# A change to a kernel

A Trainium2 kernel in raw Bass. Each change is traced through the code before it is run; then its result is given, and at the end why.

## The inputs

From the reference program:

~~~python
D_MODEL = 1024
BATCH = 1
SEQ = 256
DEPTH = 1
HEAD_DIM = 64
FOX_HEADS = 8
SWA_HEADS = 8
SWA_KV_HEADS = 2
SWA_GROUP = SWA_HEADS // SWA_KV_HEADS
WINDOW = 128
Q_BLOCK = 128
ROPE_THETA = 10000.0
N_GROUPS = 8
EXPERTS_PER_GROUP = 8
N_EXPERTS = N_GROUPS * EXPERTS_PER_GROUP
TOP_K = 2
D_EXPERT = D_MODEL // 2
MOE_BLOCK = 128
EPS = 1e-6
FOX_W = FOX_HEADS * HEAD_DIM
SWA_W = SWA_HEADS * HEAD_DIM
SWA_KV_W = SWA_KV_HEADS * HEAD_DIM
IN_SPLITS = (FOX_W, FOX_W, FOX_W, FOX_HEADS, SWA_W, SWA_KV_W, SWA_KV_W, D_MODEL, D_MODEL)
N_IN = sum(IN_SPLITS)
SPLIT_POINTS = tuple(int(v) for v in np.cumsum(IN_SPLITS)[:-1])
DEPTH_2 = 2
N_MIXERS = 2
N_MIX_HEADS = 12
W_MIX = N_MIX_HEADS * HEAD_DIM
N_MEM_HEADS = 4
W_MEM = N_MEM_HEADS * HEAD_DIM
N_MEM = 256
GMLP_CHUNK = 128
MOBA_BLOCK = 256
MOBA_TOPK = 3
MOBA_Q_BLOCK = 64
D_FF = int(math.ceil(8 * D_MODEL / 3 / 256) * 256)
ALPHA = (2.0 * DEPTH_2) ** 0.25
BETA = (8.0 * DEPTH_2) ** -0.25
LN_EPS = 1e-5
def setup_inputs(seed=0):
    out = dict(first_inputs(seed))
    for name, value in second_inputs(seed + 1).items():
        if name != "x":
            out[name + "_2"] = value
    return out
def setup_inputs(seed=0):
    import zlib
    import numpy as np
    out = dict(_drawn_inputs(seed))
    spreads = {}
    factors = {'b_gate': 4.441,
     'attn_sinks': 3.377,
     'b_group': 3.717,
     'b_expert': 4.104,
     'a_ln_v_g_2': 94.012,
     'a_ln_v_b_2': 94.418,
     'a_b_s_2': 9.187,
     'mem_2': 2.851,
     'w_mem_kv_2': 2.765}
    for name, (base, spread) in spreads.items():
        noise = np.random.default_rng([zlib.crc32(name.encode()), seed]).standard_normal(out[name].shape)
        drawn = base * np.exp(spread * noise) if base else spread * noise
        out[name] = __import__('jax').numpy.asarray(drawn.astype(out[name].dtype))
    for name, factor in factors.items():
        out[name] = (out[name] * factor).astype(out[name].dtype)
    return out
~~~

## The kernel

This version passes the check below. Parts that the changes do not touch are left out, as marked.

~~~python
import math
import numpy as np
import concourse.bass as bass
from concourse import mybir
F32 = mybir.dt.float32
F32R = mybir.dt.float32r
I32 = mybir.dt.int32
U32 = mybir.dt.uint32
ALU = mybir.AluOpType
ACT = mybir.ActivationFunctionType
X = mybir.AxisListType.X
P = 128
D = 1024
S = 256
KT = D // P
NR = 6
NB = 3
CHUNK = 2112
NS = 6
ARENA = 45056
SLOT = 4096
CAP = 32
NQ = 16
NEG = -1e30
FAR = 8192.0
SCALE = 0.125
ALPHA = 4.0 ** 0.25
EPS = 1e-6
LN_EPS = 1e-5
DFF = 2816
WM = 768
class Engine:
    def __init__(self, eng, serial=False):
        self.eng = eng
        self.serial = serial
        self.sem = None
        self.n = 0
        self.seen = {}
    def count_on(self, sem):
        self.sem, self.n = sem, 0
    def need(self, *marks):
        for m in marks:
            if m is not None and self.seen.get(m[0].name, 0) < m[1]:
                self.eng.wait_ge(m[0], m[1])
                self.seen[m[0].name] = m[1]
    def mark(self, ins):
        self.n += 1
        ins.then_inc(self.sem, 1)
        return (self.sem, self.n)
    def __call__(self, waits, op, *a, **k):
        self.need(*waits)
        if self.serial and self.n:
            self.need((self.sem, self.n))
# ... lines 54 to 58 left out
        self.free = None
class Banks:
    def __init__(self, tensors):
        self.banks = [Bank(t) for t in tensors]
        self.at = 0
    def take(self, pe):
        for _ in self.banks:
            b = self.banks[self.at % len(self.banks)]
            self.at += 1
            if b.free != Bank.HELD:
                pe.need(b.free)
                b.free = Bank.HELD
                return b
        raise ValueError("no bank is free")
class Ring:
    def __init__(self, sp, views):
# ... lines 75 to 108 stand in the diff
    def __init__(self, ring, act, dve, pe, hi, lo, round_, minus):
        self.ring, self.act, self.dve, self.pe = ring, act, dve, pe
        self.hi, self.lo, self.round, self.minus = hi, lo, round_, minus
        self.freed = [None] * NB
    def start(self):
        self.above = self.split = self.at = self.done = 0
        self.ready = []
# ... lines 116 to 132 left out
    def get(self, cut):
        i = self.at
        self.at += 1
        self.ahead(self.done + NB)
        self.pe.need(self.ready[i])
        return cut(self.hi[i % NB]), cut(self.lo[i % NB])
    def release(self, mark):
        self.freed[self.done % NB] = mark
        self.done += 1
def build(nc, T):
    sp, act, dve, pe = (Engine(e) for e in (nc.sync, nc.scalar, nc.vector, nc.tensor))
    pool = Engine(nc.gpsimd, serial=True)
    mm, tr = nc.tensor.matmul, nc.tensor.transpose
    v, a, g = nc.vector, nc.scalar, nc.gpsimd
    def sem(name):
        return nc.alloc_semaphore(name)
    def phase(tag):
        for e, n in ((pe, "pe"), (act, "act"), (dve, "dve"), (pool, "pool")):
            e.count_on(sem(f"s_{tag}_{n}"))
            e.seen.clear()
        sp.seen.clear()
    def sb(name, cols, dt=F32, rows=P):
        return nc.alloc_sbuf_tensor(name, [rows, cols], dt)
    n_load = [0]
    def load(eng, dst, src, after=(), **k):
        n_load[0] += 1
        s = sem(f"s_load{n_load[0]}")
# ... lines 160 to 162 left out
    banks = Banks([nc.alloc_psum_tensor(f"bank{i}", [P, 512], F32) for i in range(8)])
    ident, ones = sb("ident", P), sb("ones", P)
    tri = sb("tri", 2 * P)
    tri_x = sb("tri_x", P)
    m_fox, m_swa = sb("m_fox", 2 * P), sb("m_swa", 2 * P)
    vec = sb("vec", P)
    x = sb("x", 2 * D)
    iota32, iota64 = sb("iota32", 32), sb("iota64", 64)
# ... lines 171 to 175 left out
    x3 = x[:, :].rearrange("p (t d) -> p t d", t=2)
# ... lines 177 to 180 left out
    def region(name, n, at=None, dt=F32):
# ... lines 182 to 193 left out
    def over(i):
        return [k for k in range(NR + 2 * NB) if k * CHUNK < (i + 1) * SLOT and (k + 1) * CHUNK > i * SLOT]
    ring = Ring(sp, raw)
    halves = Halves(ring, act, dve, pe, hi, lo, a.copy, v.tensor_tensor)
# ... lines 198 to 204 left out
    def whole(dst_of, src):
        def go(slot, s, semaphore):
            sp.eng.dma_start(dst_of(slot), s).then_inc(semaphore, 16)
# ... lines 208 to 212 left out
    def cols(w, at, n=S):
        return [whole(lambda t: by_cols(t, n), w[:, at:at + n].rearrange("(c p) n -> p c n", p=P))]
    def rows(w, c):
        return [whole(by_rows, w[c * P:(c + 2) * P, :].rearrange("(c p) n -> p c n", p=P))]
# ... lines 217 to 220 left out
    w_in = T["w_in"][0]
    chunks = [cols(w_in, S * i) for i in range(6)] + [cols(w_in, 1536, 264), cols(w_in, 1800), cols(w_in, 2056)]
# ... lines 223 to 229 stand in the diff
    hT = [region(f"hT{i}", KT * S, FREE if i == 0 else None, F32R) for i in range(2)]
    at = top[0]
    oT = [region(f"oT{i}", KT * S, at - 2 * KT * S if i == 0 else None, F32R) for i in range(2)]
    at = top[0]
# ... lines 234 to 240 left out
    gates = region("gates", 16 * S)
    at = top[0]
# ... lines 243 to 266 left out
    C_BG, C_MG, C_MB, C_FG, C_FB, C_FIN, C_ATTN = 0, 16, 32, 48, 64, 80, 88
# ... lines 268 to 270 left out
    sinkb = tiny(8)
# ... lines 272 to 312 left out
    def rms_scale(src, t, after, junk):
        ss, r1, r2 = tiny(1), tiny(1), tiny(1)
        m = act([after], a.activation, junk, src[:, t, :], ACT.Square, accum_out=ss)
        m = dve([m], v.tensor_scalar, r1, ss, 1.0 / D, EPS, ALU.mult, ALU.add)
        m = act([m], a.activation, r1, r1, ACT.Sqrt)
        return r2, dve([m], v.reciprocal, r2, r1)
    def turn(src, after, put):
        bs = [banks.take(pe) for _ in range(0, KT, 2)]
# ... lines 321 to 331 left out
        def __init__(self, dst, gain, after=None):
# ... lines 333 to 346 left out
        def __init__(self, dst, gain, off, tmp, midway=None):
# ... lines 348 to 392 left out
    def mm3(out, ah, al, bh, bl, start, stop):
        mm(out, ah, bl, start=start, stop=False)
        mm(out, ah, bh, start=False, stop=False)
        return mm(out, al, bh, start=False, stop=stop)
    def pair(t):
        return [w.rearrange("p (c s) -> p c s", s=S) for w in t]
    def across(src, src_marks, empty):
# ... lines 400 to 411 stand in the diff
    def down(src, src_marks, empty):
# ... lines 413 to 424 stand in the diff
    def keep(dst, marks, e=None, op=None):
        e, op = e or act, op or a.copy
        def empty(src, m):
            marks.append(e([m], op, dst, src))
            return marks[-1]
        return empty
    m_q, m_k, m_vf, m_p = [], [], [], []
    pj3, vf3 = (w.rearrange("p (t n) -> p t n", t=2) for w in (pj, vf))
# ... lines 433 to 443 left out
    wh, wl = halves.get(lambda t: by_cols(t, 264))
    sh, sl = pair(hT)
# ... lines 446 to 451 left out
        b.free = act([m], a.copy, pj3[:, t, 0:264], b.t[:, 0:264])
# ... lines 453 to 470 left out
        m2 = dve([m], v.tensor_scalar, ang[:, t * 32:(t + 1) * 32], inv, posf[:, t:t + 1], None, ALU.mult)
# ... lines 472 to 484 left out
    def forget_sums():
        b = banks.take(pe)
        pe.need(m_lf, c_mask)
        for r in (0, 32, 64, 96):
            mm(b.t[r:r + 8, 0:S], lf[:, 0:8], tri[:, :], start=True, stop=False)
            last = mm(b.t[r:r + 8, P:S], lf[:, 8:16], tri[:, 0:P], start=False, stop=True)
        m = pe.mark(last)
        marks = []
        for r in (0, 64):
            marks.append(act([m, c_ck], a.activation, cq[r:r + 8, :], b.t[r:r + 8, 0:S], ACT.Copy, scale=8.0))
            marks.append(dve([m, c_ck, marks[-1]], v.scalar_tensor_tensor, ckv[r + 32:r + 40],
                             b.t[r + 32:r + 40, 0:S].unsqueeze(1).broadcast_to([8, 8, S]), -8.0,
                             d8[r + 32:r + 40, :].unsqueeze(2).broadcast_to([8, 8, S]), ALU.mult, ALU.mult))
        b.free = marks[-1]
        return marks
    m_gate = []
    def gate(i):
        def empty(src, m):
            for h in range(2):
                n = 2 * i + h
                m_gate.append(act([m], a.activation, gates[:, n * S:(n + 1) * S], src[:, h * S:(h + 1) * S],
                                  ACT.Identity, bias=vec[:, C_BG + n:C_BG + n + 1]))
            return m_gate[-1]
        across(hT, m_hT, empty)
    rot3 = rot.rearrange("p (t n) -> p t n", t=2)
    m_rot = []
# ... lines 511 to 516 stand in the diff
        dve.need(m_sc, *m_p)
        dve.need(*m_rot)
# ... lines 519 to 521 left out
        m1 = dve([], v.tensor_tensor, tmp[3], hv[:, :, 0:32], si, ALU.mult)
        for at, i, j, op in ((0, 0, 1, ALU.subtract), (32, 2, 3, ALU.add)):
            qo = rot3[:, t, 0:512].rearrange("p (g k d) -> p k g d", g=4, k=2)[:, :, :, at:at + 32]
            ko = rot3[:, t, 512:640].rearrange("p (k d) -> p k d", k=2)[:, :, at:at + 32]
            for k in range(2):
                dve([m1], v.tensor_tensor, qo[:, k], tmp[i][:, 4 * k:4 * k + 4], tmp[j][:, 4 * k:4 * k + 4], op)
# ... lines 528 to 534 stand in the diff
        pe.need(m_rot[t])
        for i in range(4):
            last = tr(b.t[:, i * P:(i + 1) * P], rot3[:, t, i * P:(i + 1) * P], ident[:, :])
        m = pe.mark(last)
        b.free = act([m], a.copy, qsT.rearrange("p (g s) -> p g s", g=4)[:, :, t * P:(t + 1) * P],
                     b.t[:, :].rearrange("p (g s) -> p g s", g=4))
# ... lines 541 to 543 left out
        last = tr(b.t[:, t * P:(t + 1) * P], rot3[:, t, 512:640], ident[:, :])
    m = pe.mark(last)
    b.free = act([m], a.copy, ksT, b.t[:, 0:S])
    m_qs.append(b.free)
    def by_parity(n):
        return [list(range(0, n, 2)), list(range(1, n, 2))]
# ... lines 550 to 554 left out
    class Job:
        def __init__(self, heads, qt, nkt, rows_of, score, value, mask, ready, put, sinks=None):
            self.heads, self.qt, self.nkt, self.width = heads, qt, nkt, P * nkt
            self.score, self.value, self.mask, self.ready, self.put, self.sinks = score, value, mask, ready, put, sinks
            self.nm, self.sm, self.rc = tiny(heads), tiny(heads), tiny(heads)
            per = 512 // self.width
# ... lines 561 to 574 stand in the diff
                parts = [job.score(hs[i], job.qt, w) for _, hs in pair]
                for k in range(len(parts[0])):
                    for b, part in zip(bs, parts):
# ... lines 578 to 580 left out
        def soften(u, b, m):
            job, hs = units[u]
# ... lines 583 to 586 left out
            nm = job.nm[:, pick]
# ... lines 588 to 591 left out
            else:
                src = p3
                m = dve([m, m_pt.get(u - 4)], v.scalar_tensor_tensor, p3, s3, SCALE,
                        job.mask.unsqueeze(1).broadcast_to([P, nh, w]), ALU.mult, ALU.add)
                b.free = m
# ... lines 597 to 602 stand in the diff
                        scale=SCALE if job.mask is None else 1.0, accum_out=job.sm[:, h:h + 1])
# ... lines 604 to 609 stand in the diff
            b = banks.take(pe)
            pe.need(m_p[u])
# ... lines 612 to 615 left out
        def values(u):
            job, hs = units[u]
            pe.need(m_pt[u])
            for i, h in enumerate(hs):
# ... lines 620 to 623 left out
                for kt in range(job.nkt):
                    at = i * job.width + kt * P
                    last = mm(o, buf.pt[u % 2][:, at:at + P], job.value(h, kt), start=(kt == 0), stop=(kt == job.nkt - 1))
            m = buf.pt_free[u % 2] = pe.mark(last)
            if hs is job.last:
# ... lines 629 to 637 stand in the diff
                    n = buf.n_o % 2
                    buf.n_o += 1
                    o = buf.o[n][:, 0:nh * 64]
# ... lines 641 to 645 left out
        def outputs():
            while done:
                job, h0, nh, n, o, mo = done.pop(0)
                b = banks.take(pe)
                pe.need(mo)
                for i in range(nh // 2):
# ... lines 652 to 669 stand in the diff
        outputs()
    def put_o(first, dst, marks, after=()):
        h3, l3 = pair(dst)
        def put(h0, nh, qt, src, m):
# ... lines 674 to 678 left out
    buf = Buffers(pb, ptb, osb2)
    qT3, kT3, qs3 = (w.rearrange("p (c s) -> p c s", s=S) for w in (qT, kT, qsT))
    m_o = []
# ... lines 682 to 687 left out
    def swa_score(h, qt, width):
        r = rows64(h // 4)
        return [(qs3[r, h % 4, qt * P:(qt + 1) * P], ksT[r, 0:width])]
    pe.need(*m_vf)
# ... lines 692 to 699 stand in the diff
        wh, wl = halves.get(by_four)
        for j in range(0, 4, 2):
            b = banks.take(pe)
            for h in range(2):
                n = slice((j + h) * P, (j + h + 1) * P)
                for c in range(4):
                    last = mm3(b.t[:, h * S:(h + 1) * S], wh[:, c, n], wl[:, c, n], oh3[:, 4 * k + c, :],
                               ol3[:, 4 * k + c, :], c == 0, c == 3)
# ... lines 708 to 717 stand in the diff
    def swa_part(at, src, m):
        gs = gates[:, 8 * S:][:, at]
        m1 = dve([m] + m_f, v.tensor_tensor, gs, gs, src, ALU.mult)
        m2 = dve([m1], v.tensor_tensor, gs, gs, gates[:, at], ALU.add)
        h, l = (z[:, at] for z in mT)
# ... lines 723 to 751 stand in the diff
        bs = [banks.take(pe) for _ in range(4)]
        for c in order:
            m = onto(bs, src, marks[c:c + 2], c, c == order[0], c == order[-1])
        return bs, m
    bs, m = project(mT, m_mT, (0, 2, 4, 6))
    m_x = []
# ... lines 758 to 764 stand in the diff
    def up_chunk(w, q, c):
        src = w[4 * q:4 * q + 4].rearrange("e (p c r) n -> p e c (r n)", c=4, r=2)[:, :, c, :]
# ... lines 767 to 776 left out
    old = [(e.sem, e.n) for e in (pe, act, dve)]
    xr = region("xr", 2 * D, FREE)
    h2T = region("h2T", KT * S)
    sel = [region(f"sel{i}", S) for i in range(2)]
    gsel = [region(f"gsel{i}", S) for i in range(2)]
    gselT = [region(f"gselT{i}", S) for i in range(2)]
    xT_e = [region(f"xe{i}", KT * P) for i in range(2)]
    sil, gp, gT = region("sil", 512), region("gp", 512), region("gT", 512)
    ys = [region(f"ys{i}", D) for i in range(2)]
# ... lines 786 to 795 left out
    xr4 = xr.rearrange("p (t k n) -> p t k n", t=2, k=8)
    ring_m = Ring(sp, big)
    freed = ring.freed + [[m] for m in halves.freed + halves.freed]
    ring_m.freed = [[m for k in over(i) for m in freed[k]] for i in range(NS)]
    ring_m.plan([sem(f"s_m_ring{i}") for i in range(NS)], moe_chunks)
# ... lines 801 to 813 left out
        last = mm(b.t[0:72, 0:S], wr3[:, c, :], h2T3[:, c, :], start=(c == 0), stop=(c == KT - 1))
# ... lines 815 to 820 left out
        last = tr(b.t[:, t * 72:(t + 1) * 72], lt[:, t * P:(t + 1) * P], ident[0:72, 0:72])
    m = pe.mark(last)
    for t in range(2):
        r, mr = r_x[t]
# ... lines 825 to 828 left out
    Am, A3 = both(0, 128)
    Gm, G3 = both(128, 128)
    pos, pos3 = both(256, 128)
    off = rr[:, 384:512]
    tmp, tmp3 = both(512, 128)
    pick, ga = rr[:, 640:896], rr[:, 896:1152]
    _, top3 = both(1152, 16)
    _, sh3 = both(1168, 16)
    eg, eg3 = both(1184, 16)
    _, oh3 = both(1200, 16)
    es, es3 = both(1216, 16)
    _, top3e = both(1232, 16)
    gif, se, dif, e2 = (rr[:, 1248 + 2 * i:1250 + 2 * i] for i in range(4))
    _, tif3 = both(1256, 4)
# ... lines 843 to 864 left out
    md = dve([], v.tensor_tensor, dif, top3e[:, :, 1], top3e[:, :, 0], ALU.subtract)
    md = act([md], a.activation, e2, dif, ACT.Exp)
# ... lines 867 to 871 left out
    pick4, ga4 = (w.rearrange("p (t k e) -> p t k e", t=2, k=2) for w in (pick, ga))
# ... lines 873 to 882 left out
    for t in range(2):
        dve([], v.tensor_scalar, xr4[:, t].rearrange("p k n -> p n k"), x3[:, t, :].rearrange("p (n k) -> p n k", k=8),
            r_x[t][0], None, ALU.mult)
    md = dve([md, m_se], v.scalar_tensor_tensor, gt3[:, :, 0], e2, 1.0, se, ALU.add, ALU.mult)
# ... lines 887 to 903 stand in the diff
    n_rounds = nc.values_load(rounds[0:1, 0:1], min_val=1, max_val=nr,
# ... lines 905 to 910 stand in the diff
        with nc.sync.If(rnd > 0):
            for i in range(NS):
                for go, src in ring_m.chunks[i]:
# ... lines 914 to 957 stand in the diff
            for t in range(2):
                for h in range(2):
                    b = banks.take(pe)
                    m = pe.mark(mm(b.t[:, :], gselT[n][:, t * P:(t + 1) * P], ys[n][:, h * 512:(h + 1) * 512],
                                   start=True, stop=True))
                    xs = x3[:, t, h * 512:(h + 1) * 512]
                    acc[2 * t + h] = b.free = dve([m, acc[2 * t + h]], v.tensor_tensor, xs, b.t[:, :], xs, ALU.add)
            gT_free[n] = y_free[n] = m
        def memory(layer):
# ... lines 967 to 976 left out
            for t in range(2):
                for c in range(KT):
                    last = mm(b.t[:, t * S:(t + 1) * S], memT3[:, c, t * P:(t + 1) * P], w[:, c, S:2 * S],
                              start=(c == 0), stop=(c == KT - 1))
# ... lines 981 to 990 stand in the diff
            xe = xT_e[n].rearrange("p (k n) -> p k n", k=8)
            h1, h3 = banks.take(pe), banks.take(pe)
            pe.need(*m_xe[q])
# ... lines 994 to 1005 left out
            x_free[n] = m
            ms = h1.free = act([m, s_free], a.activation, sil, h1.t[:, :], ACT.Silu)
# ... lines 1008 to 1015 stand in the diff
                last = tr(b.t[:, r * P:(r + 1) * P], gp[:, r * P:(r + 1) * P], ident[:, :])
            g_free = pe.mark(last)
            m = b.free = act([g_free, gt_free], a.copy, gT, b.t[:, :])
# ... lines 1019 to 1035 left out
            for r in range(4):
# ... lines 1037 to 1040 left out
                                  w[:, e, h * 512:(h + 1) * 512], start=(r == 0), stop=(r == 3))
                m = gt_free = pe.mark(last)
                ring_m.release(m)
# ... lines 1044 to 1051 stand in the diff
        for s in ring_m.sems + [e.sem for e in (pe, act, dve, pool)]:
            g.sem_clear(s)
        nc.all_engine_barrier()
# ... lines 1055 to 1074 stand in the diff
    qmT = region("qmT", 2 * S)
    at = top[0]
# ... lines 1077 to 1080 left out
    at = top[0]
# ... lines 1082 to 1084 left out
    uT, vg, vh = region("uT", 6 * S), region("vg", 2 * WM), region("vh", 2 * WM)
# ... lines 1086 to 1091 left out
    z3 = zb.rearrange("p (t d) -> p t d", t=2)
    buf = Buffers(pb, ptb, osb2)
    l_gf = load(act, gb[0], T["final_norm"].partition_broadcast(P))
    l_lv = [load(act, lvg, T["a_ln_v_g_2"][0].partition_broadcast(P)),
# ... lines 1096 to 1103 stand in the diff
    z_free = [m_T[-1], m_res[0], m_res[1]]
    l_bs = [load(sp, bsb[64 * k:64 * k + 64, :].rearrange("p (c t) -> p c t", c=6),
                 T["a_b_s_2"][0].rearrange("(c k) t -> k c t", k=2)[k].partition_broadcast(64), z_free)
            for k in range(2)]
    def gains(gain, bias, after):
        return [load(sp, w, v_.partition_broadcast(P), after) for w, v_ in zip(gb, (gain, bias))]
    def normed(bs, m_bs, m_res, l_gb, c_g, c_b, out=None):
        l_g, l_b = l_gb
        marks = []
        for t in range(2):
            st, ag, r1, r2 = tiny(12), tiny(2), tiny(1), tiny(1)
# ... lines 1115 to 1121 stand in the diff
            m = dve([m], v.tensor_scalar, r1, ag[:, 1:2], LN_EPS, None, ALU.add)
            m = act([m], a.activation, r1, r1, ACT.Sqrt)
# ... lines 1124 to 1127 left out
            else:
                m2 = dve([l_g], v.scalar_tensor_tensor, z3[:, t, :], z3[:, t, :], ag[:, 0:1], gb[0], ALU.subtract,
# ... lines 1130 to 1133 left out
        m_T = turn(lambda t, c: z3[:, t, c * P:(c + 1) * P], marks, Split(xT, c_g, c_b, wb))
# ... lines 1135 to 1139 left out
    def mem_jobs(layer, m_qm, marks, after):
        km3 = kmem[:, layer * 512:(layer + 1) * 512].rearrange("p (c s) -> p c s", s=S)
        vm3 = vmem[:, layer * 512:(layer + 1) * 512].rearrange("p (t n) -> p t n", t=2)
        qm3 = qmT.rearrange("p (c s) -> p c s", s=S)
# ... lines 1144 to 1150 stand in the diff
        bs = [banks.take(pe) for _ in range(4)]
        sg_free, f_free, m_f = [None, None], [None, None], {}
        for i in range(n_f + 1):
            if i < n_f:
# ... lines 1155 to 1164 left out
                across(xT, m_T, times)
                if i == n_f - 1:
                    warm(ACT.Sqrt)
# ... lines 1168 to 1174 stand in the diff
    def gelu(dst, marks):
        def empty(src, m):
            marks.append(act([m], a.activation, dst, src, ACT.Gelu_apprx_tanh))
            return marks[-1]
# ... lines 1179 to 1193 stand in the diff
        m = dve([m], v.reciprocal, r2, r1)
# ... lines 1195 to 1202 stand in the diff
        b = banks.take(pe)
        b4 = b.t[:, :].rearrange("p (c t s) -> p c t s", c=2, t=2)
# ... lines 1205 to 1212 left out
        at = slice((i // 2) * S, (i // 2 + 2) * S)
        w = vg[:, at]
        bias = bsb[:, i // 2 * P:(i // 2 + 2) * P].rearrange("p (c s) -> p c s", c=2)
        for c in range(2):
            m1 = b.free = dve([m] + l_bs, v.tensor_tensor, w[:, c * S:(c + 1) * S].rearrange("p (t s) -> p t s", t=2),
                              b4[:, c], bias[:, c:c + 1, :].broadcast_to([P, 2, P]), ALU.add)
        m1 = dve([m1] + m_u, v.tensor_tensor, w, w, uT[:, at], ALU.mult)
# ... lines 1220 to 1226 stand in the diff
    m_T, m_res, z_free = normed(bs, m, m_res, l_gb, C_FG, C_FB)
    m_q, m_k, m_vb, m_qm = [], [], [], []
# ... lines 1229 to 1231 left out
    def heads4(i):
        at = slice(2 * i * S, (2 * i + 2) * S)
        return [lambda: across(xT, m_T, keep(qb[:, at], m_q)), lambda: across(xT, m_T, keep(kb[:, at], m_k)),
                lambda: (act.need(*z_free), down(xT, m_T, keep(vb3[:, :, i * S:(i + 1) * S], m_vb)))]
    def moba_jobs(i, marks):
        def score(h, qt, width):
            r = rows64(h % 2)
            return [(qb3[r, 2 * i + h // 2, qt * P:(qt + 1) * P], kb3[r, 2 * i + h // 2, 0:width])]
        def value(h, kt):
# ... lines 1241 to 1260 stand in the diff
    stores = []
    def store(t, m):
        s = sem(f"s_out{t}")
        sp.need(m)
        sp.eng.dma_start(T["out"][0, t * P:(t + 1) * P, :], x3[:, t, :]).then_inc(s, 16)
        stores.append((s, 16))
    normed(bs, m, m_res, l_gb, 0, 0, out=store)
# ... lines 1268 to 1287 left out
~~~

## The check

Each version is built for the chip and then run in the instruction-level simulator with its race detector on. The run must end, and the outputs must be finite and agree with the reference within bounds. A version can fail by a data race, a semaphore race, a deadlock, NaN or inf, wrong values, a read of memory that it has not written, or a refusal by the build. The simulator fills memory that was never written with NaN and refuses most reads of bytes that still belong to an earlier tile.

## Change 1, to the kernel above

~~~diff
--- before.py
+++ after.py
@@ -75,34 +75,37 @@
         self.sp = sp
         self.views = views
         self.freed = [[] for _ in views]
-    def plan(self, sems, chunks):
-        n = len(self.views)
-        self.sems, self.chunks = sems, chunks
-        self.at = self.done = 0
-        count = [0] * n
+    def plan(self, sems, chunks, begin=0):
+        self.sems, self.chunks, self.begin = sems, chunks, begin
+        self.at = self.done = self.loaded = 0
+        count = [0] * len(self.views)
         self.ready = []
         for i, parts in enumerate(chunks):
-            count[i % n] += 16 * len(parts)
-            self.ready.append((sems[i % n], count[i % n]))
+            s = self.slot(i)
+            count[s] += 16 * len(parts)
+            self.ready.append((sems[s], count[s]))
+    def slot(self, i):
+        return (i + self.begin) % len(self.views)
     def width(self, i):
         return sum(math.prod(src.shape) for _, src in self.chunks[i]) // P
     def load(self, i):
-        s = i % len(self.views)
+        s = self.slot(i)
         self.sp.need(*self.freed[s])
         for go, src in self.chunks[i]:
             go(self.views[s], src, self.sems[s])
-    def first(self):
-        for i in range(min(len(self.views), len(self.chunks))):
+        self.loaded = i + 1
+    def first(self, n=None):
+        for i in range(self.loaded, min(n or len(self.views), len(self.chunks))):
             self.load(i)
     def get(self, eng):
         i = self.at
         self.at += 1
         eng.need(self.ready[i])
-        return self.views[i % len(self.views)]
+        return self.views[self.slot(i)]
     def release(self, mark):
         i = self.done
         self.done += 1
-        self.freed[i % len(self.views)] = [mark]
+        self.freed[self.slot(i)] = [mark]
         if i + len(self.views) < len(self.chunks):
             self.load(i + len(self.views))
 class Halves:
@@ -223,7 +226,7 @@
     chunks += [cols(w_in, 2312 + S * i) for i in range(8)]
     chunks += [short(T[n][0], c) for n in ("w_proj_fox", "w_proj_swa") for c in (0, 512)]
     chunks += [rows(T["w_out"][0], c) for c in (0, 2, 4, 6)]
-    ring.plan([sem(f"s_a_ring{i}") for i in range(NR)], chunks)
+    ring.plan([sem(f"s_a_ring{i}") for i in range(NR)], chunks, -len(chunks) % NR)
     halves.start()
     wr, brt, g8 = region("wr", KT * 72, LATE), region("brt", 72), tiny(8)
     wr3 = by_cols(wr, 72)
@@ -400,12 +403,12 @@
         wh, wl = halves.get(by_cols)
         sh, sl = pair(src)
         b = banks.take(pe)
-        for j in range(2):
-            for c in range(KT):
-                pe.need(src_marks[c])
+        for c in range(KT):
+            pe.need(src_marks[c])
+            for j in range(2):
                 n = slice(j * P, (j + 1) * P)
                 last = mm3(b.t[:, j * S:(j + 1) * S], wh[:, c, n], wl[:, c, n], sh[:, c, :], sl[:, c, :],
-                           c == 0, c == KT - 1)
+                           c + j == 0, c + j == KT)
         m = pe.mark(last)
         halves.release(m)
         b.free = empty(b.t[:, :], m)
@@ -413,12 +416,12 @@
         wh, wl = halves.get(by_cols)
         sh, sl = pair(src)
         b = banks.take(pe)
-        for t in range(2):
-            for c in range(KT):
-                pe.need(src_marks[c])
+        for c in range(KT):
+            pe.need(src_marks[c])
+            for t in range(2):
                 at = slice(t * P, (t + 1) * P)
                 last = mm3(b.t[:, t * S:(t + 1) * S], sh[:, c, at], sl[:, c, at], wh[:, c, :], wl[:, c, :],
-                           c == 0, c == KT - 1)
+                           c + t == 0, c + t == KT)
         m = pe.mark(last)
         halves.release(m)
         b.free = empty(b.t[:, :].rearrange("p (t n) -> p t n", t=2), m)
@@ -511,6 +514,8 @@
     tmp = [w_[:, 0:320].rearrange("p (h d) -> p h d", h=10) for w_ in (osb, pb[0], pb[1], pb[2])]
     for t in range(2):
         gate(t)
+        if t == 0:
+            m_ck = forget_sums()
         hv = pj3[:, t, 8:648].rearrange("p (h d) -> p h d", h=10)
         cs = sn[:, 64 + 32 * t:96 + 32 * t].unsqueeze(1).broadcast_to([P, 10, 32])
         si = sn[:, 32 * t:32 * t + 32].unsqueeze(1).broadcast_to([P, 10, 32])
@@ -528,7 +533,6 @@
             m = dve([m1], v.tensor_tensor, ko, tmp[i][:, 8:10], tmp[j][:, 8:10], op)
         m_rot.append(m)
     gate(2)
-    m_ck = forget_sums()
     m_qs = []
     for t in range(2):
         b = banks.take(pe)
@@ -561,14 +565,14 @@
             self.units = [(self, row[i:i + per]) for i in range(0, heads // 2, per) for row in rows_of]
             self.out, self.last = {}, self.units[-1][1]
     PER_BANK = 8
-    def attend(buf, jobs, fill=(), last=False):
+    def attend(buf, jobs, fill={}, hold=0):
         units = [u for j in jobs for u in j.units]
         m_p, m_pt = {}, {}
         done = []
         def scores(pair):
             bs = [banks.take(pe) for _ in pair]
             for job, _ in pair:
-                pe.need(*job.ready)
+                pe.need(*job.ready())
             job = pair[0][0]
             w = job.width
             for i in range(len(pair[0][1])):
@@ -597,6 +601,7 @@
                 m = dve([m], v.tensor_reduce, nm, p3, X, ALU.max, negate=True)
             if job.sinks is not None:
                 m = dve([m], v.scalar_tensor_tensor, nm, job.sinks[:, pick], -1.0, nm, ALU.mult, ALU.min)
+            m_max = m
             act.need(m, m_pt.get(u - 4))
             for i, h in enumerate(hs):
                 m = act([], a.activation, p3[:, i, :], src[:, i, :], ACT.Exp, bias=job.nm[:, h:h + 1],
@@ -604,6 +609,9 @@
             if job.mask is None:
                 b.free = m
             m_p[u] = m
+            if hs is job.last and job.sinks is not None:
+                mr = dve([m_max], v.tensor_tensor, job.rc, job.sinks[:, 0:job.heads], job.nm, ALU.add)
+                m_p[u] = act([mr], a.activation, job.rc, job.rc, ACT.Exp)
         def turned(u):
             job, hs = units[u]
             n = len(hs) * job.width
@@ -629,9 +637,7 @@
                 rc = job.rc
                 dve.need(m_p[u])
                 if job.sinks is not None:
-                    mr = dve([], v.tensor_tensor, rc, job.sinks[:, 0:job.heads], job.nm, ALU.add)
-                    mr = act([mr], a.activation, rc, rc, ACT.Exp)
-                    dve.need(dve([mr], v.tensor_tensor, job.sm, job.sm, rc, ALU.add))
+                    dve.need(dve([], v.tensor_tensor, job.sm, job.sm, rc, ALU.add))
                 mr = dve([], v.reciprocal, rc, job.sm)
                 for k in sorted(job.out):
                     h0, nh = k * PER_BANK, min(PER_BANK, job.heads - k * PER_BANK)
@@ -652,18 +658,16 @@
                     last = tr(b.t[:, i * P:(i + 1) * P], o[:, i * P:(i + 1) * P], ident[:, :])
                 m = buf.o_free[n] = pe.mark(last)
                 b.free = job.put(h0, nh, job.qt, b.t[:, 0:nh * 64].rearrange("p (c s) -> p c s", s=P), m)
-        steps, filled = len(units) + 3, 0
-        for step in range(steps + 1):
+        for step in range(len(units) + 4):
             if step % 2 == 0 and step < len(units):
                 bs, m = scores(units[step:step + 2])
                 for i in range(2):
                     soften(step + i, bs[i], m)
-            while filled < len(fill) and filled * steps < (step + 1) * len(fill):
-                fill[filled]()
-                filled += 1
+            for go in fill.get(step, ()):
+                go()
             if 0 <= step - 2 < len(units):
                 turned(step - 2)
-            if not last:
+            if step >= hold:
                 outputs()
             if 0 <= step - 3 < len(units):
                 values(step - 3)
@@ -692,8 +696,7 @@
     dve.need(l_sink, c_mask)
     put_f, put_s = put_o(0, oT, m_o), put_o(4, oT, m_o)
     jobs = [Job(8, qt, qt + 1, by_parity(8), fox_score, lambda h, kt: vf3[:, kt, h * 64:h * 64 + 64],
-                m_fox[:, P:] if qt == 0 else m_fox[:, :], m_q + m_k + m_ck, put_f) for qt in range(2)]
-    attend(buf, jobs, [lambda i=i: gate(i) for i in range(3, 8)], last=True)
+                m_fox[:, P:] if qt == 0 else m_fox[:, :], lambda: m_q + m_k + m_ck, put_f) for qt in range(2)]
     mh3, ml3 = pair(mT)
     oh3, ol3 = pair(oT)
     def onward(k, i, empty):
@@ -708,10 +711,11 @@
             m = pe.mark(last)
             b.free = empty(slice((4 * i + j) * S, (4 * i + j + 2) * S), b.t[:, :], m)
         halves.release(m)
-    m_f, m_mT = [], []
-    act.need(*m_gate)
-    m_sig = [act([], a.activation, gates[:, i * 8 * S:(i + 1) * 8 * S], gates[:, i * 8 * S:(i + 1) * 8 * S], ACT.Sigmoid)
-             for i in range(2)]
+    m_f, m_mT, m_sig = [], [], []
+    def sigmoids():
+        for i in range(2):
+            at = slice(i * 8 * S, (i + 1) * 8 * S)
+            m_sig.append(act(m_gate, a.activation, gates[:, at], gates[:, at], ACT.Sigmoid))
     def fox_part(at, src, m):
         m_f.append(dve([m] + m_sig, v.tensor_tensor, gates[:, at], gates[:, at], src, ALU.mult))
         return m_f[-1]
@@ -723,29 +727,33 @@
         mh = act([m2], a.copy, h, gs)
         m_mT.extend([dve([mh], v.tensor_tensor, l, gs, h.bitcast(F32), ALU.subtract)] * 2)
         return m1
-    jobs = [Job(8, qt, qt + 1, [[0, 1, 2, 3], [4, 5, 6, 7]], swa_score,
-                lambda h, kt: pj3[:, kt, 648 + 64 * (h // 4):712 + 64 * (h // 4)],
-                m_swa[:, P:] if qt == 0 else m_swa[:, :], m_qs + m_p, put_s, sinks=sinkb) for qt in range(2)]
-    pe.need(*m_o)
-    attend(buf, jobs, [lambda i=i: onward(0, i, fox_part) for i in range(2)])
+    jobs += [Job(8, qt, qt + 1, [[0, 1, 2, 3], [4, 5, 6, 7]], swa_score,
+                 lambda h, kt: pj3[:, kt, 648 + 64 * (h // 4):712 + 64 * (h // 4)],
+                 m_swa[:, P:] if qt == 0 else m_swa[:, :], lambda: m_qs + m_p, put_s, sinks=sinkb) for qt in range(2)]
+    def fox_onward(i):
+        pe.need(*m_o)
+        onward(0, i, fox_part)
+    fill = {step: [lambda i=i: gate(i)] for step, i in zip((0, 1, 2, 4, 6), range(3, 8))}
+    fill.update({10: [sigmoids], 13: [lambda: fox_onward(0)], 15: [lambda: fox_onward(1)]})
+    attend(buf, jobs, fill, 7)
     pe.need(*m_o)
     for i in range(2):
         onward(1, i, swa_part)
     def onto(bs, src, marks, c0, begin, end):
         wh, wl = halves.get(by_rows)
         sh, sl = pair(src)
-        order = [(c, t) for t in range(2) for c in range(2)] if end else [(c, t) for c in range(2) for t in range(2)]
+        halves_of_x = [(t, h) for t in range(2) for h in range(2)]
+        order = [(c, t, h) for t, h in halves_of_x for c in range(2)] if end else \
+            [(c, t, h) for c in range(2) for t, h in halves_of_x]
         m = []
-        for c, t in order:
+        for c, t, h in order:
             pe.need(marks[c])
-            n = slice(t * P, (t + 1) * P)
-            for h in range(2):
-                w = slice(h * 512, (h + 1) * 512)
-                last = mm3(bs[2 * t + h].t[:, :], sh[:, c0 + c, n], sl[:, c0 + c, n], wh[:, c, w], wl[:, c, w],
-                           begin and c == 0, end and c == 1)
+            n, w = slice(t * P, (t + 1) * P), slice(h * 512, (h + 1) * 512)
+            last = mm3(bs[2 * t + h].t[:, :], sh[:, c0 + c, n], sl[:, c0 + c, n], wh[:, c, w], wl[:, c, w],
+                       begin and c == 0, end and c == 1)
             if c == 1:
                 m.append(pe.mark(last))
-        halves.release(m[1])
+        halves.release(m[-1])
         return m
     def project(src, marks, order):
         warm(ACT.Sqrt)
@@ -758,7 +766,7 @@
     for t in range(2):
         for h in range(2):
             xs = x3[:, t, h * 512:(h + 1) * 512]
-            mx = bs[2 * t + h].free = dve([m[t]], v.tensor_tensor, xs, bs[2 * t + h].t[:, :], xs, ALU.add)
+            mx = bs[2 * t + h].free = dve([m[2 * t + h]], v.tensor_tensor, xs, bs[2 * t + h].t[:, :], xs, ALU.add)
         m_x.append(mx)
     w1, w3, w2 = T["w1"][0], T["w3"][0], T["w2"][0]
     moe_chunks = []
@@ -887,17 +895,56 @@
     md = dve([md], v.reciprocal, gt3[:, :, 0], gt3[:, :, 0])
     md = dve([md], v.tensor_tensor, gt3[:, :, 1], gt3[:, :, 0], e2, ALU.mult)
     md = dve([md], v.tensor_tensor, ga3, pick3, gt.unsqueeze(2).broadcast_to([P, 4, 64]), ALU.mult)
+    m1 = dve([m], v.tensor_tensor, pos, b.t[:, 0:128], Am, ALU.mult)
+    m2 = dve([], v.tensor_scalar, off, Am, -1.0, FAR, ALU.add, ALU.mult)
+    m_pos = dve([m1, m2], v.tensor_tensor, pos, pos, off, ALU.add)
+    m_G = dve([md], v.tensor_tensor, G3, ga4[:, :, 0, :], ga4[:, :, 1, :], ALU.add)
     nr = S // CAP
     mxc, rfl, cap8 = tiny(1), tiny(1), tiny(nr)
     mc = dve([], v.tensor_scalar, cap8, iota64[:, 0:nr], float(CAP), None, ALU.mult)
-    mx = dve([m], v.tensor_reduce, mxc, b.t[:, 128:192], X, ALU.max)
+    mx = b.free = dve([m], v.tensor_reduce, mxc, b.t[:, 128:192], X, ALU.max)
     mx = dve([mx, mc], v.tensor_scalar, cap8, cap8, mxc, None, ALU.is_lt)
     mx = dve([mx], v.tensor_reduce, rfl, cap8, X, ALU.add)
     m_rounds = dve([mx], v.tensor_copy, rounds[:, :], rfl)
-    dve([md], v.tensor_tensor, G3, ga4[:, :, 0, :], ga4[:, :, 1, :], ALU.add)
-    m1 = b.free = dve([m], v.tensor_tensor, pos, b.t[:, 0:128], Am, ALU.mult)
-    m2 = dve([], v.tensor_scalar, off, Am, -1.0, FAR, ALU.add, ALU.mult)
-    dve([m1, m2], v.tensor_tensor, pos, pos, off, ALU.add)
+    sel_free, gsel_free, gT_free, x_free, y_free = [None] * 2, [None] * 2, [None] * 2, [None] * 2, [None] * 2
+    m_gsT, m_xe, m_y = {}, {}, {}
+    z0 = [pool(m_x, g.memset, w, 0.0) for w in sel + gsel] if CAP < 32 else []
+    dve.need(*z0)
+    def gather(q):
+        n, at = q % 2, 4 * (q % NQ)
+        sel4 = sel[n].rearrange("p (t e s) -> p t e s", t=2, e=4)
+        gsel4 = gsel[n].rearrange("p (t e s) -> p t e s", t=2, e=4)
+        for t in range(2):
+            e4 = pos3[:, t, at:at + 4].unsqueeze(2).broadcast_to([P, 4, CAP])
+            g4 = G3[:, t, at:at + 4].unsqueeze(2).broadcast_to([P, 4, CAP])
+            i4 = iota32[:, 0:CAP].unsqueeze(1).broadcast_to([P, 4, CAP])
+            m = dve([m_pos, sel_free[n]], v.tensor_tensor, sel4[:, t, :, 0:CAP], i4, e4, ALU.is_equal)
+            mg = dve([m, m_G, gsel_free[n]], v.tensor_tensor, gsel4[:, t, :, 0:CAP], sel4[:, t, :, 0:CAP], g4, ALU.mult)
+        s3 = sel[n].rearrange("p (t n) -> p t n", t=2)
+        g3 = gsel[n].rearrange("p (t n) -> p t n", t=2)
+        xe = xT_e[n].rearrange("p (k n) -> p k n", k=8)
+        pe.need(m)
+        marks = []
+        for k0 in (0, 4):
+            b = banks.take(pe)
+            for k in range(4):
+                for t in range(2):
+                    last = mm(b.t[:, k * P:(k + 1) * P], xr4[:, t, k0 + k, :], s3[:, t, :],
+                              start=(t == 0), stop=(t == 1))
+            mk = pe.mark(last)
+            b.free = dve([mk, x_free[n]], v.tensor_tensor, xe[:, k0:k0 + 4, :],
+                         b.t[:, :].rearrange("p (k n) -> p k n", k=4),
+                         g8[:, k0:k0 + 4].unsqueeze(2).broadcast_to([P, 4, P]), ALU.mult)
+            marks.append(b.free)
+        sel_free[n] = mk
+        m_xe[q] = marks
+        b = banks.take(pe)
+        pe.need(mg)
+        for t in range(2):
+            last = tr(b.t[:, t * P:(t + 1) * P], g3[:, t, :], ident[:, :])
+        gsel_free[n] = pe.mark(last)
+        m_gsT[q] = b.free = act([gsel_free[n], gT_free[n]], a.copy, gselT[n], b.t[:, 0:S])
+    gather(0)
     before = [(e.sem, e.n) for e in (pe, act, dve, pool)] + l_r
     for e in (sp, act, dve, pool, pe):
         e.need(m_rounds)
@@ -905,6 +952,18 @@
                               skip_runtime_bounds_check_because="an expert has 1 to 256 tokens")
     for e, n in ((pe, "pe"), (act, "act"), (dve, "dve"), (pool, "pool")):
         e.count_on(sem(f"s_m_{n}"))
+    w_fin, w_fout = T["w_ffn_in_2"], T["w_ffn_out_2"]
+    chunks = []
+    for layer, (wi, order) in enumerate(((T["a_w_in_2"][0], (6, 3, 4, 5, 0, 1, 2)),
+                                        (T["b_w_in_2"][0], (9, 0, 3, 6, 1, 4, 7, 2, 5, 8)))):
+        chunks += [cols(wi, S * i) for i in order]
+        chunks += [rows(T["w_mix_out_2"][layer], c) for c in (6, 0, 2, 4)]
+        for i in range(DFF // S + 1):
+            if i < DFF // S:
+                chunks += [cols(w_fin[layer], S * i), cols(w_fin[layer], DFF + S * i)]
+            if i > 0:
+                chunks.append(rows(w_fout[layer], 2 * (i - 1)))
+    ring.plan([sem(f"s_b_ring{i}") for i in range(NR)], chunks, 4)
     memT3 = memT.rearrange("p (c s) -> p c s", c=KT)
     mem3 = memr.rearrange("p (t d) -> p t d", t=2)
     with nc.Fori(0, n_rounds) as rnd:
@@ -914,44 +973,10 @@
                     go(ring_m.views[i], src, ring_m.sems[i])
         for e in (pe, act, dve, pool):
             e.need(*before)
-        sel_free, gsel_free, gT_free, x_free, y_free = [None] * 2, [None] * 2, [None] * 2, [None] * 2, [None] * 2
-        m_gsT, m_xe, m_y = {}, {}, {}
+        for w in (sel_free, gsel_free, gT_free, x_free, y_free):
+            w[:] = [None, None]
+        m_gsT[0], m_xe[0], m_pos, m_G = None, [], None, None
         acc = [None] * 4
-        def gather(q):
-            n = q % 2
-            sel4 = sel[n].rearrange("p (t e s) -> p t e s", t=2, e=4)
-            gsel4 = gsel[n].rearrange("p (t e s) -> p t e s", t=2, e=4)
-            pool.need(sel_free[n], gsel_free[n])
-            for t in range(2):
-                e4 = pos3[:, t, 4 * q:4 * q + 4].unsqueeze(2).broadcast_to([P, 4, CAP])
-                g4 = G3[:, t, 4 * q:4 * q + 4].unsqueeze(2).broadcast_to([P, 4, CAP])
-                i4 = iota32[:, 0:CAP].unsqueeze(1).broadcast_to([P, 4, CAP])
-                m = dve([sel_free[n]], v.tensor_tensor, sel4[:, t, :, 0:CAP], i4, e4, ALU.is_equal)
-                mg = dve([m, gsel_free[n]], v.tensor_tensor, gsel4[:, t, :, 0:CAP], sel4[:, t, :, 0:CAP], g4, ALU.mult)
-            s3 = sel[n].rearrange("p (t n) -> p t n", t=2)
-            g3 = gsel[n].rearrange("p (t n) -> p t n", t=2)
-            xe = xT_e[n].rearrange("p (k n) -> p k n", k=8)
-            pe.need(m)
-            marks = []
-            for k0 in (0, 4):
-                b = banks.take(pe)
-                for k in range(4):
-                    for t in range(2):
-                        last = mm(b.t[:, k * P:(k + 1) * P], xr4[:, t, k0 + k, :], s3[:, t, :],
-                                  start=(t == 0), stop=(t == 1))
-                mk = pe.mark(last)
-                b.free = dve([mk, x_free[n]], v.tensor_tensor, xe[:, k0:k0 + 4, :],
-                             b.t[:, :].rearrange("p (k n) -> p k n", k=4),
-                             g8[:, k0:k0 + 4].unsqueeze(2).broadcast_to([P, 4, P]), ALU.mult)
-                marks.append(b.free)
-            sel_free[n] = mk
-            m_xe[q] = marks
-            b = banks.take(pe)
-            pe.need(mg)
-            for t in range(2):
-                last = tr(b.t[:, t * P:(t + 1) * P], g3[:, t, :], ident[:, :])
-            gsel_free[n] = pe.mark(last)
-            m_gsT[q] = b.free = act([gsel_free[n], gT_free[n]], a.copy, gselT[n], b.t[:, 0:S])
         def combine(q):
             n = q % 2
             pe.need(m_gsT[q], m_y[q])
@@ -981,10 +1006,6 @@
             m = pe.mark(last)
             b.free = act([m], a.copy, vm, b.t[:, :])
             ring_m.release(m)
-        if CAP < 32:
-            z0 = [pool([], g.memset, w, 0.0) for w in sel + gsel]
-            dve.need(*z0)
-        gather(0)
         g_free = s_free = gt_free = None
         for q in range(NQ):
             n = q % 2
@@ -1008,8 +1029,9 @@
             s_free = h3.free = dve([ms, g_free], v.tensor_tensor, gp.rearrange("p (r n) -> p n r", r=4),
                                    sil.rearrange("p (n r) -> p n r", r=4),
                                    h3.t[:, :].rearrange("p (n r) -> p n r", r=4), ALU.mult)
-            if q + 1 < NQ:
-                gather(q + 1)
+            if q + 1 == NQ:
+                m_pos = dve([], v.tensor_scalar, pos, pos, -float(CAP), None, ALU.add)
+            gather(q + 1)
             b = banks.take(pe)
             pe.need(s_free)
             for r in range(4):
@@ -1044,8 +1066,12 @@
             act.need(y_free[n])
             for h, yb_ in enumerate((ya, yb)):
                 m_y[q] = yb_.free = act([m], a.copy, ys[n][:, h * 512:(h + 1) * 512], yb_.t[:, :])
+        ring.freed = [[m for k in range(NS) if i in over(k) for m in ring_m.freed[k]] for i in range(NR)]
+        with nc.sync.If(rnd >= n_rounds - 1):
+            ring.first(2)
+        ring.freed = [[] for _ in range(NR)]
         combine(NQ - 1)
-        dve([acc[3]], v.tensor_scalar, pos, pos, -float(CAP), None, ALU.add)
+        r_y = [rms_scale(x3, t, acc[2 * t + 1], ys[0])[0] for t in range(2)]
         for e in (sp, act, dve, pool, pe):
             e.need((dve.sem, dve.n), (act.sem, act.n), (pe.sem, pe.n))
         nc.all_engine_barrier()
@@ -1055,20 +1081,7 @@
     phase("b")
     for b in banks.banks:
         b.free = None
-    ring.freed = [[] for _ in range(NR)]
     halves.freed = [None] * NB
-    w_fin, w_fout = T["w_ffn_in_2"], T["w_ffn_out_2"]
-    chunks = []
-    for layer, (wi, order) in enumerate(((T["a_w_in_2"][0], (6, 3, 4, 5, 0, 1, 2)),
-                                        (T["b_w_in_2"][0], (9, 0, 3, 6, 1, 4, 7, 2, 5, 8)))):
-        chunks += [cols(wi, S * i) for i in order]
-        chunks += [rows(T["w_mix_out_2"][layer], c) for c in (6, 0, 2, 4)]
-        for i in range(DFF // S + 1):
-            if i < DFF // S:
-                chunks += [cols(w_fin[layer], S * i), cols(w_fin[layer], DFF + S * i)]
-            if i > 0:
-                chunks.append(rows(w_fout[layer], 2 * (i - 1)))
-    ring.plan([sem(f"s_b_ring{i}") for i in range(NR)], chunks)
     ring.first()
     halves.start()
     xT = [region(f"xT{i}", KT * S, FREE if i == 0 else None, F32R) for i in range(2)]
@@ -1096,8 +1109,7 @@
             load(act, lvb, T["a_ln_v_b_2"][0].partition_broadcast(P))]
     m_n = []
     for t in range(2):
-        r, m = rms_scale(x3, t, None, uT[:, 0:D])
-        m_n.append(dve([m], v.tensor_scalar, z3[:, t, :], x3[:, t, :], r, None, ALU.mult))
+        m_n.append(dve([], v.tensor_scalar, z3[:, t, :], x3[:, t, :], r_y[t], None, ALU.mult))
     halves.ahead(2)
     m_T = turn(lambda t, c: z3[:, t, c * P:(c + 1) * P], m_n, Split(xT, C_FIN, None, wb))
     m_res = [pool([m_n[t], l_gf], g.tensor_tensor, x3[:, t, :], z3[:, t, :], gb[0], ALU.mult) for t in range(2)]
@@ -1115,7 +1127,7 @@
             for h in range(2):
                 zs, xs = z3[:, t, h * 512:(h + 1) * 512], x3[:, t, h * 512:(h + 1) * 512]
                 b = bs[2 * t + h]
-                m = b.free = dve([m_bs[t], m_res[t]] + z_free, v.scalar_tensor_tensor, zs, xs, ALPHA, b.t[:, :],
+                m = b.free = dve([m_bs[2 * t + h], m_res[t]] + z_free, v.scalar_tensor_tensor, zs, xs, ALPHA, b.t[:, :],
                                  ALU.mult, ALU.add)
                 m = dve([m], v.bn_stats, st[:, 6 * h:6 * h + 6], zs)
             m = dve([m], v.bn_aggr, ag, st)
@@ -1144,7 +1156,7 @@
         def score(h, qt, width):
             return [(qm3[rows64(h % 2), h // 2, qt * P:(qt + 1) * P], km3[rows64(h % 2), h // 2, :])]
         put = put_o(6, catT, marks, after)
-        return [Job(4, qt, 2, by_parity(4), score, lambda h, kt: vm3[:, kt, h * 64:h * 64 + 64], None, m_qm, put)
+        return [Job(4, qt, 2, by_parity(4), score, lambda h, kt: vm3[:, kt, h * 64:h * 64 + 64], None, lambda: m_qm, put)
                 for qt in range(2)]
     def ffn(m_T):
         n_f = DFF // S
@@ -1168,7 +1180,7 @@
             if i > 0:
                 n = (i - 1) % 2
                 m = onto(bs, fT[n], [m_f[i - 1]] * 2, 0, i == 1, i == n_f)
-                f_free[n] = m[1]
+                f_free[n] = m[-1]
         return bs, m
     m_u, m_v, m_qm = [], [], []
     vg3, vh3 = (w.rearrange("p (t n) -> p t n", t=2) for w in (vg, vh))
@@ -1179,15 +1191,22 @@
         return empty
     across(xT, m_T, keep(qmT, m_qm))
     m_cat = []
+    m_g = []
+    def v_part(i):
+        down(xT, m_T, keep(vg3[:, :, i * S:(i + 1) * S], m_v))
+        if i == 2:
+            m_g.append(act(m_v, a.activation, vg, vg, ACT.Gelu_apprx_tanh))
+    def u_part(i):
+        across(xT, m_T, gelu(uT[:, 2 * i * S:(2 * i + 2) * S], m_u))
     attend(buf, mem_jobs(0, m_qm, m_cat, m_res),
-           [lambda i=i: down(xT, m_T, keep(vg3[:, :, i * S:(i + 1) * S], m_v)) for i in range(3)])
-    m_v = [act(m_v, a.activation, vg, vg, ACT.Gelu_apprx_tanh)]
+           {0: [lambda: v_part(0)], 1: [lambda: v_part(1)], 3: [lambda: v_part(2)], 5: [lambda: u_part(0)],
+            7: [lambda: u_part(1)]})
     dve.need(*z_free)
     m_vh = []
     for t in range(2):
         st, ag, r1, r2 = tiny(18), tiny(2), tiny(1), tiny(1)
         for h in range(3):
-            m = dve(m_v, v.bn_stats, st[:, 6 * h:6 * h + 6], vg3[:, t, h * 256:(h + 1) * 256])
+            m = dve(m_g, v.bn_stats, st[:, 6 * h:6 * h + 6], vg3[:, t, h * 256:(h + 1) * 256])
         m = dve([m], v.bn_aggr, ag, st)
         m = dve([m], v.tensor_scalar, r1, ag[:, 1:2], LN_EPS, None, ALU.add)
         m = act([m], a.activation, r1, r1, ACT.Sqrt)
@@ -1195,8 +1214,7 @@
         m = dve([m], v.tensor_scalar, vh3[:, t, :], vg3[:, t, :], ag[:, 0:1], r2, ALU.subtract, ALU.mult)
         m = pool([m] + l_lv, g.tensor_tensor, vh3[:, t, :], vh3[:, t, :], lvg, ALU.mult)
         m_vh.append(pool([m], g.tensor_tensor, vh3[:, t, :], vh3[:, t, :], lvb, ALU.add))
-    for i in (0, 2, 4):
-        across(xT, m_T, gelu(uT[:, i * S:(i + 2) * S], m_u))
+    u_part(2)
     ch, cl = catT
     m_mix, mixed = [], []
     for i in range(0, 12, 4):
@@ -1220,7 +1238,7 @@
         mh = act([m1], a.copy, ch[:, at], w)
         m_mix.append(dve([mh] + m_res, v.tensor_tensor, cl[:, at], w, ch[:, at].bitcast(F32), ALU.subtract))
     bs, m = project(catT, [m_mix[c // 2] for c in range(6)] + [m_cat[-1]] * 2, (6, 0, 2, 4))
-    l_gb = gains(T["ln_mix_g_2"][0], T["ln_mix_b_2"][0], [m[1]] + m_res)
+    l_gb = gains(T["ln_mix_g_2"][0], T["ln_mix_b_2"][0], [m[-1]] + m_res)
     m_T, m_res, z_free = normed(bs, m, m_res, l_gb, C_MG, C_MB)
     l_gb = gains(T["ln_ffn_g_2"][0], T["ln_ffn_b_2"][0], m_res)
     bs, m = ffn(m_T)
@@ -1241,20 +1259,23 @@
             return vb3[:, kt, (4 * i + h) * 64:(4 * i + h) * 64 + 64]
         put = put_o(2 * i, catT, marks, m_res)
         return [Job(4, qt, qt + 1, by_parity(4), score, value, m_fox[:, P:] if qt == 0 else m_fox[:, :],
-                    [m_q[i], m_k[i], m_vb[i]], put) for qt in range(2)]
+                    lambda: [m_q[i], m_k[i], m_vb[i]], put) for qt in range(2)]
     m_c = [[] for _ in range(4)]
-    attend(buf, mem_jobs(1, m_qm, m_c[3], m_res), heads4(0))
-    attend(buf, moba_jobs(0, m_c[0]), heads4(1))
-    attend(buf, moba_jobs(1, m_c[1]), heads4(2))
     bs = []
     def some(i):
         if not bs:
             bs.extend(banks.take(pe) for _ in range(4))
         return onto(bs, catT, [m_c[i][-1]] * 2, 2 * i, i == 3, i == 2)
-    attend(buf, moba_jobs(2, m_c[2]), [lambda i=i: some(i) for i in (3, 0, 1)])
+    jobs = mem_jobs(1, m_qm, m_c[3], m_res)
+    fill = {}
+    for i in range(3):
+        jobs += moba_jobs(i, m_c[i])
+        fill.update({4 * i + k: [go] for k, go in enumerate(heads4(i))})
+    fill.update({13: [lambda: some(3)], 15: [lambda: some(0)], 18: [lambda: some(1)]})
+    attend(buf, jobs, fill)
     warm(ACT.Sqrt)
     m = some(2)
-    l_gb = gains(T["ln_mix_g_2"][1], T["ln_mix_b_2"][1], [m[1]] + m_res)
+    l_gb = gains(T["ln_mix_g_2"][1], T["ln_mix_b_2"][1], [m[-1]] + m_res)
     m_T, m_res, z_free = normed(bs, m, m_res, l_gb, C_MG + 8, C_MB + 8)
     l_gb = gains(T["ln_ffn_g_2"][1], T["ln_ffn_b_2"][1], m_res)
     bs, m = ffn(m_T)
~~~

### Trace

1. Hunks in order.
 - `Ring`: `slot(i)` with `begin`, a `loaded` counter, `first(n)`. Phase a gets `-len(chunks) % NR`.
 - `across`/`down`: c outside, one start and one stop per bank.
 - `forget_sums` moves after `gate(0)`.
 - `attend`: `ready()` call, `fill` by step, `hold`; the sink exp moves into `soften`.
 - Fox and swa jobs share one `attend`; sigmoids and `onward(0, …)` become fills.
 - `onto` returns four marks; readers use `2 * t + h` or `-1`.
 - Routing order changes; `gather(0)` moves before the loop, and `gather(16)` runs in round q=15.
 - Phase b `ring.plan(…, 4)` and `ring.first(2)` are inside the loop's last round; `rms_scale` moves into the loop with junk `ys[0]`.
 - Phase b attends are merged with step-keyed fills.

2. Ring, phase a. Chunks: 6+3+8+4+4 = 25, so begin = -25 % 6 = 5. Chunk 0 goes to slot 5, chunk 1 to slot 0, chunk 24 to (29 % 6) = 5. `ready`, `load`, `get` and `release` all go through `slot`. Chunk 6 returns to slot 5, whose `freed` was set by chunk 0's release. `Halves.ahead` is left out; the printed interface stays consistent.

3. `across` flags. `c + j == 0` holds only for (0,0), `c + j == KT` only for (7,1). The first matmul writes columns 0:256 with start and clears the whole bank's bits on all four quadrants. Does j=1 then accumulate stale data? The Trainium skill's PSUM page says a matmul without first_mm overwrites where the bit is clear. At (0,1), bits of columns 256:512 are clear, so `mm(out, ah, bl, start=False)` overwrites and the next two add. No second start drops j=0's partial sum. The same holds for `down`.

4. `onto`. Four separate banks, each with start at c=0 of `begin` and stop at c=1 of `end`. In the `end` order (t,h) is outer and c inner; marks append at c=1 as (0,0),(0,1),(1,0),(1,1), index 2t+h. In the other order the same sequence appears during c=1. `halves.release(m[-1])` is the last read of wh and wl, and `f_free[n] = m[-1]` the last of fT.

5. Phase a attention units. Fox qt=0: width 128, per 4, 2 units; qt=1: width 256, per 2, 4 units. Swa likewise: 12 units, steps 0..15, pairs never mix jobs. `oT` starts at `at - 2 * KT * S`, which is where hT lies, and gates read hT until `gate(7)` at step 6. Can an output land in oT too early? `if step >= hold` with 7 puts the output transposes behind gate(7)'s matmuls on PE, and put waits for that PE mark. PE matmuls complete in program order. Job 0's result waits in o[0] from step 4, job 1's in o[1] at step 8; job 2 at step 10 takes o[0], freed at step 7. Two buffers suffice.

6. Fox outputs: unit 5's values at step 8, output at step 9. `fox_onward(0)` at 13 and (1) at 15 do `pe.need(*m_o)` with both fox marks present. `sigmoids` at 10 follows all 16 gate marks, and `fox_part` builds `[m] + m_sig` afterwards. Weight order stays gates 0..7, fox 0,1, swa 0,1, w_out: equal to the chunk list.

7. Sinks. `m_max` is the last unit's nm write on DVE, and the semaphore count covers earlier units. DVE writes rc, ACT exps it after `mr`, and `m_p[u]` becomes that later ACT mark; `dve.need(m_p[u])` in values covers both sm and rc.

8. `forget_sums` earlier: it needs m_lf, c_mask and c_ck, all traced before. Every wait is on an earlier-traced mark, so no cycle. Whether cq or ckv share space with sn is in left-out lines.

9. Routing. `m` is still the PE mark at `m1`; `b.free` moves to the max reduce, now the last read of the bank on DVE. pos waits m1 and m2; G waits md. `gather(0)` waits m_pos and m_G. xr's writes are earlier on DVE than the mark that PE waits for.
 Question: `gather` formerly read g8 and iota32 only after `e.need(*before)`, which holds `l_r` and the pool count. The new read precedes that. The router's h2T also needs the gain, so a DVE wait may exist earlier, but those lines, and the marks for the iotas, are left out. This stays an open risk, not a shown fault. With CAP = 32, z0 is empty.

10. Loop. `before` is taken after gather(0), so round 0's `m_xe[0] = []` and `m_gsT[0] = None` are covered. At q=15, pos drops by 32 after gather(15)'s reads, each followed by a waited mark; gather(16) uses at = 0, n = 0 and waits m_pos. It writes xT_e[0] after x_free[0] of q=14, and gselT[0] after gT_free[0], the same relation as for every q. combine(15) reads gselT[1] and ys[1]. The end-of-round waits on dve, act and pe plus the barrier carry the slot-0 data into the next round. The in-place `w[:] =` keeps the closures valid.

11. Junk ys[0]: last PE read is combine(14); `acc[1]` waits for combine(15)'s PE mark, which is later. ACT waits for acc, so this is closed. `acc[2t+1]` is after acc[2t] on DVE. r_y is read after the barrier, its DVE writes waited for.

12. `ring.first(2)`: begin 4, so chunks 0,1 go to slots 4,5, columns 8448..12672. MoE slots 2 (8192..12288) and 3 (12288..16384) overlap; `over(2)` = 3,4,5 and `over(3)` = 5,6,7, so slot 4 waits freed[2], slot 5 freed[2] and freed[3]. All releases are traced by then. SP's `seen` is raised inside the If, yet the later need uses pe.n, above it after combine(15). The s_b_ring semaphores are not among those cleared. Only the last round issues, so ready = 16 is right. After the loop, `first()` loads chunks 2..5 into slots 0..3.

13. Phase b layer 0: 4 units, steps 0..7; fills at 0,1,3,5,7 give v0,v1,v2,u0,u1, then u2: chunk order 3,4,5,0,1,2. Is uT free before z is? Its first 1024 columns, exactly u_part 0 and 1, formerly held the rms junk while z3 was live.
 Layer 1: 16 units, steps 0..19. heads4(i) at 4i..4i+2 precedes its scores at 4+4i. Outputs end at steps 7, 11, 15, 19; some(3), some(0), some(1), some(2) come at 13, 15, 18 and after. Chunks 6,0,2,4 match. Banks: 4 held, 1 for values, 2 for scores: 7 of 8.

14. Weighing. No printed line shows a race, hang or wrong flag. The riskiest shown access is the early load into ring slots 4 and 5, closed by the `ring.freed = [... if i in over(k) ...]` line. The residual doubt is g8/iota32 on DVE before `before`. A pass is expected.

Verdict before the run: it passes the check (chance of passing: 83 in 100).

### Result

The version passed the check.

## Why change 1 passed

A near version failed with a data race:

~~~text
RaceCondition: Single-core race (core 0)
WRITE(ys1_2207) without proper synchronization with prior op READ(ys1_2207) which is PE instruction #3392, but this WRITE is only synchronized with PE instructions through #3391.
Prior Instruction I-5716 :  PE Matmult wait:S[s_m_dve]>=183 out=[dt.float32@bank4_set:[[512, 128], [1, 512]]] in=[dt.float32@ys1_2207_set:[[1024, 128], [1, 512]], dt.float32@gselT1_2200_set+128:[[256, 128], [1, 128]]] start_tensor_calc=True stop_tensor_calc=True tile_size=(128, 128) tile_position=(0, 0)  update:S[s_m_pe]++1
[cut]
~~~

From that version to this one:

~~~diff
--- before.py
+++ after.py
@@ -1072,5 +1072,5 @@
         ring.freed = [[] for _ in range(NR)]
         combine(NQ - 1)
-        r_y = [rms_scale(x3, t, acc[2 * t + 1], ys[1])[0] for t in range(2)]
+        r_y = [rms_scale(x3, t, acc[2 * t + 1], ys[0])[0] for t in range(2)]
         for e in (sp, act, dve, pool, pe):
             e.need((dve.sem, dve.n), (act.sem, act.n), (pe.sem, pe.n))
~~~

The new `rms_scale(x3, t, acc[2 * t + 1], ys[0])` stands after `combine(NQ - 1)`. Its Square on ScalarE writes 1024 junk columns while PE may still be in that combine. For t = 0 it waits on `acc[1]`, whose DVE add waits on the PE matmul for t = 0, h = 1. The t = 1 matmuls may still be pending.

`combine(15)` has n = 1 and reads `ys[1]`. In the near version the junk went there. The message names a PE read of 512 columns of `ys1` with `gselT1` at +128, which is `combine(15)` at t = 1, h = 0 (#3392). The write was synchronized only through #3391, which fits t = 0, h = 1. That is a write after read across engines with no wait.

With `ys[0]`, the last PE readers are those of `combine(14)`, issued before `combine(15)`. The Trainium skill's TensorE page says matmuls start and complete in program order, so the mark behind `acc[1]` covers them. The second junk write is ordered too: the t = 0 Sqrt on ScalarE waits through DVE for the first Square. The deciding rule, that a wait must reach the buffer's last reader on the other engine, comes from the message and the code.

On a chip. No chip run of this version is shown, and a pass in the simulator leaves that open.

The trace in hindsight. The forecast was right. Step 11 decided it: it placed the last PE read of `ys[0]` in `combine(14)` and compared it with the mark behind `acc[1]`. It did not ask about the second Square into the same columns, which the Sqrt chain orders. Step 14 named the ring load as riskiest, while the near failure lay in the junk buffer. Step 1 is false in one point: it puts the phase b `ring.plan(…, 4)` inside the loop's last round, but the diff has it before `with nc.Fori(0, n_rounds)`, and only `ring.first(2)` stands under the `If`. The verdict did not rest on that. Step 9 left g8 and iota32 open on left-out lines; the pass shows no race there in the simulator. Step 8's doubt about the space of cq and ckv, step 2's `Halves.ahead` and the placement of `combine(14)` also rested on left-out lines; the pass raises nothing against them.

To carry over. When a change moves a computation with a junk output next to a double-buffered loop's tail, check that the wait taken reaches the last reader of that exact buffer, since a mark from the middle of the last combine covers only the matmuls issued up to it.
